# A change to a kernel

A Trainium2 kernel in Tile. Each change is traced through the code before it is run; then its result is given, and at the end why.

## The inputs

From the reference program:

~~~python
D_MODEL = 1024
BATCH = 1
SEQ = 256
DEPTH = 2
N_A_LAYERS = DEPTH // 2
N_B_LAYERS = DEPTH - N_A_LAYERS
N_SUBLAYERS = 3
GLA_HEADS = 4
GLA_DK = D_MODEL // 2 // GLA_HEADS
GLA_DV = D_MODEL // GLA_HEADS
GLA_GATE_RANK = 16
GLA_TAU = 16.0
GLA_CHUNK = 64
MLA_HEADS = 8
QK_NOPE = 128
QK_ROPE = 64
V_HEAD = 128
KV_LORA = 256
Q_LORA = 384
ROPE_THETA = 10000.0
Q_BLOCK = 128
D_FF = 2816
EPS = 1e-6
MAX_POS_OFFSET = 1024
kernel_name = 'gla_mla_yoco_hybrid'
_drawn_inputs = setup_inputs
def setup_inputs(seed: int = 0) -> dict:
    key = jax.random.key(seed)
    ks = jax.random.split(key, 24)
    D = D_MODEL
    f32 = jnp.float32
    def w(k, shape, fan_in):
        return jax.random.normal(k, shape, f32) * fan_in ** -0.5
    def gain(k, shape):
        return 1.0 + 0.1 * jax.random.normal(k, shape, f32)
    def bias(k, shape):
        return 0.01 * jax.random.normal(k, shape, f32)
    gla_in_cols = 2 * GLA_HEADS * GLA_DK + 2 * GLA_HEADS * GLA_DV + GLA_GATE_RANK
    offsets = jax.random.randint(ks[2], (BATCH, 1), 0, MAX_POS_OFFSET, dtype=jnp.int32)
    return {
        'x': jax.random.normal(ks[0], (BATCH, SEQ, D), f32),
        'c': jax.random.normal(ks[1], (BATCH, D), f32),
        'positions': offsets + jnp.arange(SEQ, dtype=jnp.int32)[None, :],
        'cond_w': w(ks[3], (DEPTH, D, 3 * N_SUBLAYERS * D), D),
        'cond_b': bias(ks[4], (DEPTH, 3 * N_SUBLAYERS * D)),
        'norm_g': gain(ks[5], (DEPTH, N_SUBLAYERS, 2, D)),
        'ffn_w_gu': w(ks[6], (DEPTH, 2, D, 2 * D_FF), D),
        'ffn_w_down': w(ks[7], (DEPTH, 2, D_FF, D), D_FF),
        'gla_w_in': w(ks[8], (N_A_LAYERS, D, gla_in_cols), D),
        'gla_w_gate_up': w(ks[9], (N_A_LAYERS, GLA_GATE_RANK, GLA_HEADS * GLA_DK), GLA_GATE_RANK),
        'gla_b_gate': 0.1 * jax.random.normal(ks[10], (N_A_LAYERS, GLA_HEADS * GLA_DK), f32),
        'gla_g_out': gain(ks[11], (N_A_LAYERS, GLA_DV)),
        'gla_w_out': w(ks[12], (N_A_LAYERS, GLA_HEADS * GLA_DV, D), GLA_HEADS * GLA_DV),
        'kv_g_in': gain(ks[13], (D,)),
        'kv_cond_w': w(ks[14], (D, 2 * D), D),
        'kv_cond_b': bias(ks[15], (2 * D,)),
        'mla_w_kv_a': w(ks[16], (D, KV_LORA + QK_ROPE), D),
        'mla_g_kv': gain(ks[17], (KV_LORA,)),
        'mla_w_kv_b': w(ks[18], (KV_LORA, MLA_HEADS * (QK_NOPE + V_HEAD)), KV_LORA),
        'mla_w_dq': w(ks[19], (N_B_LAYERS, D, Q_LORA), D),
        'mla_g_q': gain(ks[20], (N_B_LAYERS, Q_LORA)),
        'mla_w_uq': w(ks[21], (N_B_LAYERS, Q_LORA, MLA_HEADS * (QK_NOPE + QK_ROPE)), Q_LORA),
        'mla_w_out': w(ks[22], (N_B_LAYERS, MLA_HEADS * V_HEAD, D), MLA_HEADS * V_HEAD),
    }
def setup_inputs(seed=0):
    import zlib
    import numpy as np
    out = dict(_drawn_inputs(seed))
    spreads = {}
    factors = {'kv_cond_b': 8.0, 'mla_g_q': 4.422}
    for name, (base, spread) in spreads.items():
        noise = np.random.default_rng([zlib.crc32(name.encode()), seed]).standard_normal(out[name].shape)
        drawn = base * np.exp(spread * noise) if base else spread * noise
        out[name] = __import__('jax').numpy.asarray(drawn.astype(out[name].dtype))
    for name, factor in factors.items():
        out[name] = (out[name] * factor).astype(out[name].dtype)
    return out
~~~

## The kernel

This version passes the check below. Parts that the changes do not touch are left out, as marked.

~~~python
from contextlib import ExitStack
import heapq
import numpy as np
import concourse.bass as bass
import concourse.tile as tile
from concourse import mybir
from concourse._compat import with_exitstack
F32 = mybir.dt.float32
F32R = mybir.dt.float32r
BF16 = mybir.dt.bfloat16
U8 = mybir.dt.uint8
I32 = mybir.dt.int32
AF = mybir.ActivationFunctionType
ALU = mybir.AluOpType
AX = mybir.AxisListType
P = 128
D = 1024
KT = D // P
NFF = 11
EPS = 1e-6
NEG = -3.0e38
TAU = 16.0
FFN, GLA, MLA = 0, 1, 2
SUBS = [(0, 0, FFN), (0, 1, GLA), (0, 2, FFN), (1, 0, FFN), (1, 1, MLA), (1, 2, FFN)]
LAGS = [10.2799, 7.2443, 9.4799, 6.9606, 4.9599, -4.7389]
CAPS = [32, 28, 26, 31, 30, 31]
CHAIN = -2.2125
SPLIT = [-2.0349, 10.708, -3.7217, -4.1519, 3.4987, -4.2215]
LOAD = 4.1553
SPANS = [74.4236, 65.0, 142.1562, 97.1863, 50.9282, 86.2791]
COND = 18.33
KV_SHIFT = 12.14
AT_ONCE = -1000.0
OPENING = -940.0
PATIENCE = 0.405
NW, NRAW, NCRAW = 34, 4, 4
class Op:
    __slots__ = ("idx", "eng", "fn", "cost", "preds", "succ", "left", "ready", "key", "tiles", "first",
                 "start", "end", "cap", "urgent", "prev", "table", "banks")
class Order:
    LATENCY = {
        "dma": {"scalar": 2.0, "vector": 5.0, "tensor": 1.0},
        "tensor": {"tensor": 0.0, "scalar": 0.2, "vector": 0.2},
        "scalar": {"tensor": 0.27, "scalar": 0.15, "vector": 0.145},
        "vector": {"tensor": 0.256, "scalar": 0.17, "vector": 0.13, "gpsimd": 0.2},
        "gpsimd": {"vector": 0.06},
        "loads": {"vector": 3.0},
    }
    TABLE = {AF.Exp: 1, AF.Ln: 2, AF.Silu: 3, AF.Sin: 4}
    WRITES = ("out", "accum_out", "ap", "dst")
    def __init__(self, tc):
        self.tc, self.nc = tc, tc.nc
        self.ops = []
        self.h = 0
        self.pos = [0.0, 0.0]
        self.off = None
        self.at = None
        self.shift = 0.0
        self.sub = 0
        self.task = None
        self.cap = None
        self.along = self.queue = None
        self.last = {}
        self.hist = {}
        self.tags = {}
        self.tile_tag = {}
        self.tile_ops = {}
    def tile(self, pool, shape, dt, name, tag, bufs):
        t = pool.tile(list(shape), dt, name=name, tag=tag, bufs=bufs)
        self.tags[tag] = bufs
        self.tile_tag[t.tensor.name] = tag
        return t
    class Engine:
        def __init__(self, order, name):
            self.order, self.name = order, name
        def __getattr__(self, method):
            return lambda *args, **kw: self.order.note(self.name, method, args, kw)
    def engine(self, name):
        return Order.Engine(self, name)
    @staticmethod
    def region(ap):
        dims = list(ap.ap)
        step = dims[0][0]
        lo = ap.offset % step if step else ap.offset
        hi = lo + sum(s * (n - 1) for s, n in dims[1:] if s > 0) + 1
        p0 = ap.offset // step if step else 0
        if str(ap.space).endswith(bass.MemoryType.PSUM):
            lo, hi = lo // 512 * 512, -(-hi // 512) * 512
        return p0, p0 + dims[0][1], lo, hi
    def cost(self, eng, method, outs, ins, kw):
        o = outs[0]
        n = 1
        for d in o.shape[1:]:
            n *= d
        psum = any(str(i.space).endswith(bass.MemoryType.PSUM) for i in ins)
        if method == "dma_start":
            src = kw["in_"]
            return max(0.1, n * o.shape[0] * 4 / 360e3)
        if eng == "tensor":
            if method == "transpose":
                return 0.109
            if ins[0].dtype == F32R:
                return n / 2400.0 + 0.003 if n >= 256 else 0.213
            return max(n, 64) * 4 / 2400.0 + 0.005
        if eng == "scalar":
            ptr = sum(1 for k in ("scale", "bias") if isinstance(kw.get(k), bass.AP))
            return 0.833e-3 * n + (0.05 if psum else 0.092) + 0.093 * ptr + (0.09 if "accum_out" in kw else 0.0)
        if eng == "gpsimd":
            return (0.464 + 0.165 * (n - 1)) if kw.get("op") == ALU.pow else 0.05 + 1e-3 * n
        ptr = 0.06 if any(isinstance(kw.get(k), bass.AP) for k in ("scalar", "scalar1", "scalar2")) \
            and (method == "tensor_scalar" or not psum) and method != "tensor_tensor_reduce" else 0.0
        if method in ("tensor_copy", "tensor_scalar", "memset") and not psum \
                and not str(o.space).endswith(bass.MemoryType.PSUM) and n > 1:
            return 0.521e-3 * n + 0.068 + ptr
        if method == "tensor_reduce":
            n = 1
            for d in ins[0].shape[1:]:
                n *= d
        if psum and method in ("tensor_reduce", "tensor_tensor", "copy_predicated"):
            return 1.042e-3 * n + 0.068
        return 1.042e-3 * n + ptr + (0.125 if psum else 0.068) + (0.07 if method == "tensor_tensor_reduce" else 0.0)
    def note(self, eng, method, args, kw):
        nc = self.nc
        names = {"matmul": ("out", "lhsT", "rhs"), "memset": ("ap", "constant")}.get(method, ("out", "in_"))
        kw = dict(zip(names, args), **kw)
        outs = [v for k, v in kw.items() if k in self.WRITES and isinstance(v, bass.AP)]
        ins = [v for k, v in kw.items() if k not in self.WRITES and isinstance(v, bass.AP)]
        op = Op()
        op.idx = len(self.ops)
        op.eng = {"sync": "dma", "gpsimd": "loads"}[eng] if method == "dma_start" else eng
        op.fn = lambda: getattr(getattr(nc, eng), method)(**kw)
        op.table = self.TABLE.get(kw.get("func")) if eng == "scalar" else None
        op.cost = self.cost(eng, method, outs, ins, kw)
        h = self.h
        if self.at is not None:
            op.key = self.at
        else:
            op.key = self.pos[h] + LAGS[self.sub] * h + self.shift
            if eng == "tensor":
                self.pos[h] += op.cost
        if self.off is not None:
            op.key += self.off
        elif op.eng in ("dma", "loads"):
            op.key += LOAD
        elif eng != "tensor":
            op.key += CHAIN
        op.urgent = self.off is None or self.off == AT_ONCE
        op.cap = self.cap
        op.preds, op.tiles, op.first, op.prev, op.banks = {}, [], [], None, set()
        seen = set()
        for aps, write in ((ins, False), (outs, True)):
            for ap in aps:
                if str(ap.space).endswith(bass.MemoryType.DRAM):
                    continue
                name = ap.tensor.name
                r = self.region(ap)
                if eng != "tensor" and str(ap.space).endswith(bass.MemoryType.PSUM):
                    op.banks.update((name, b) for b in range(r[2], r[3], 512))
                hist = self.hist.setdefault(name, [])
                keep = []
                for e in hist:
                    (q, qr, qw) = e
                    if qr[0] < r[1] and r[0] < qr[1] and qr[2] < r[3] and r[2] < qr[3] and q is not op:
                        if write or qw:
                            op.preds[q.idx] = q
                        if write and r[0] <= qr[0] and qr[1] <= r[1] and r[2] <= qr[2] and qr[3] <= r[3]:
                            continue
                    keep.append(e)
                keep.append((op, r, write))
                self.hist[name] = keep
                if name in self.tile_tag and name not in seen:
                    seen.add(name)
                    if name not in self.tile_ops:
                        self.tile_ops[name] = 0
                        op.first.append(name)
                    self.tile_ops[name] += 1
                    op.tiles.append(name)
        if self.along is not None:
            self.tile_ops[self.along] = 0
            op.first.append(self.along)
        if method == "memset" and outs[0].tensor.name in self.tile_tag and self.ops:
            q = self.ops[-1]
            op.preds[q.idx] = q
        if self.queue is not None:
            q = self.last.get(self.queue)
            if q is not None:
                op.preds.setdefault(q.idx, q)
                op.prev = q
            self.last[self.queue] = op
        op.succ = []
        for q in op.preds.values():
            q.succ.append(op)
        op.left = len(op.preds)
        op.ready = 0.0
        self.ops.append(op)
    @staticmethod
    def latency(a, b):
        if b.eng in ("dma", "loads"):
            return 1.25
        if a.eng == "dma" and a.key < OPENING:
            return 1.0
        return Order.LATENCY[a.eng].get(b.eng, 0.2)
    def issue(self):
        engines = ("tensor", "scalar", "vector", "gpsimd", "dma", "loads")
        free = dict.fromkeys(engines, 0.0)
        pending = {e: [] for e in engines}
        avail = {e: [] for e in engines}
        slots = {t: [0.0] * n for t, n in self.tags.items()}
        wait = {t: [] for t in self.tags}
        left = dict(self.tile_ops)
        last = dict.fromkeys(left, 0.0)
        for op in self.ops:
            if op.left == 0:
                heapq.heappush(pending[op.eng], (0.0, op.key, op.idx, op))
        order = []
        table = None
        bank = {}
        while True:
            best = None
            for e in engines:
# ... lines 221 to 224 left out
                else:
                    continue
                if best is None or t < best[0]:
                    best = (t, e)
            if best is None:
                break
            t, e = best
            while pending[e] and pending[e][0][0] <= t + 1e-9:
                _, k, i, op = heapq.heappop(pending[e])
                heapq.heappush(avail[e], (k, i, op))
            if not avail[e]:
                continue
            free[e] = t
# ... lines 238 to 240 left out
            for n in op.first:
                tag = self.tile_tag[n]
                need[tag] = need.get(tag, 0) + 1
            for tag, c in need.items():
                s = slots[tag]
                c += max(0, self.tags[tag] - op.cap) if op.cap is not None and tag == "w" else 0
                if len(s) < c:
                    blocked = (tag, None)
# ... lines 249 to 252 left out
            if blocked:
                if blocked[1] is None:
                    wait[blocked[0]].append(op)
                else:
                    heapq.heappush(pending[e], (blocked[1], k, i, op))
                continue
            after = 0.0
            for b in op.banks:
                q = bank.get(b)
                if q is not None and q.eng != e:
                    after = max(after, q.end + self.latency(q, op))
            if after > t + 1e-9:
                heapq.heappush(pending[e], (after, k, i, op))
                continue
            if op.cost > 0.5 and not op.urgent:
                soon = [p for p in pending[e] if p[3].urgent and p[0] <= t + PATIENCE]
                if soon:
                    heapq.heappush(avail[e], (k, i, op))
# ... lines 271 to 273 left out
            for n in op.first:
                slots[self.tile_tag[n]].pop(0)
            if op.table is not None and op.table != table:
                table, t = op.table, t + 1.28
            op.start, op.end = t, t + op.cost
            free[e] = op.end
            for b in op.banks:
                bank[b] = op
            order.append(op)
            for n in op.tiles:
                left[n] -= 1
                tag = self.tile_tag[n]
                first = 1.25 if tag in ("raw", "craw") else 0.27
                last[n] = max(last[n], op.end + (2.0 if e == "dma" else first))
                if left[n] == 0:
                    tag = self.tile_tag[n]
                    slots[tag].append(last[n])
                    slots[tag].sort()
                    for w in wait[tag]:
                        heapq.heappush(pending[w.eng], (max(w.ready, last[n]), w.key, w.idx, w))
                    wait[tag] = []
            for q in op.succ:
                q.left -= 1
                q.ready = max(q.ready, op.end + (0.0 if q.prev is op else self.latency(op, q)))
                if q.left == 0:
                    heapq.heappush(pending[q.eng], (q.ready, q.key, q.idx, q))
        if len(order) != len(self.ops):
            stuck = {t: len(w) for t, w in wait.items() if w}
            raise RuntimeError(f"no order: {len(order)} of {len(self.ops)} issued, waiting {stuck} at {t:.1f}")
        order.sort(key=lambda o: (o.start, o.idx))
        place = {o.idx: i for i, o in enumerate(order)}
        assert all(place[i] < place[o.idx] for o in order for i in o.preds)
        self.end = max(o.end for o in order)
        prev = {}
        for op in order:
            ins = op.fn().ins
            for tag in {self.tile_tag[n] for n in op.first}:
                if tag in prev and prev[tag].engine != ins.engine:
                    self.tc.add_manual_dep(
# ... lines 313 to 316 left out
class Pair:
    def __init__(self, banks):
        self.banks = banks
    def __getitem__(self, at):
        rows, cols = at
        n = cols.start // 512
        return self.banks[n][rows, cols.start - 512 * n:cols.stop - 512 * n]
def _cody_waite():
    two_pi = 2.0 * np.pi
    parts, rest = [], two_pi
    for _ in range(3):
        m, e = np.frexp(rest)
        part = np.ldexp(np.floor(m * 256.0) / 256.0, e)
        parts.append(float(np.float32(part)))
        rest -= part
    parts.append(float(np.float32(rest)))
    return parts
@with_exitstack
def trunk_kernel(ctx: ExitStack, tc: tile.TileContext, a: dict, out: bass.AP):
    order = Order(tc)
    class nc:
        vector, scalar, tensor = order.engine("vector"), order.engine("scalar"), order.engine("tensor")
        gpsimd, sync = order.engine("gpsimd"), order.engine("sync")
    PSUM = bass.MemoryType.PSUM
    const = ctx.enter_context(tc.tile_pool(name="const", bufs=1))
    pool = ctx.enter_context(tc.tile_pool(name="pool", bufs=1))
    small = ctx.enter_context(tc.tile_pool(name="small", bufs=8))
    psum = ctx.enter_context(tc.tile_pool(name="psum", bufs=2, space=PSUM))
    def wtile(name, dt=F32, shape=(P, 1024)):
        return order.tile(pool, shape, dt, name, "w", NW)
    def raw_tile(tag="raw", bufs=NRAW):
        return order.tile(pool, [P, 1024], F32, tag, tag, bufs)
    def yt():
        return Pair([order.tile(psum, [P, 512], F32, "y", f"y{order.h}", 2) for _ in range(2)])
    def ut():
        return order.tile(psum, [P, 512], F32, "u", f"u{order.h}", 1)
    def tt():
        return order.tile(psum, [P, 512], F32, "t", f"t{order.h}", 1)
    def st(n=8, name="st"):
        return order.tile(small, [P, n], F32, name, f"s{n}", 12)
    warm = const.tile([P, 8], F32, name="warm")
    nc.vector.memset(warm, 0.0)
    nc.scalar.activation(out=warm, in_=warm, func=AF.Silu)
    order.at = -2000.0
    x_sb = [const.tile([P, D], F32, name=f"x{h}") for h in range(2)]
    cact = const.tile([P, D], F32, name="cact")
    crow = const.tile([8, P], F32, name="crow")
    nc.sync.dma_start(out=crow, in_=a["c"].rearrange("o (k p) -> (o k) p", k=8))
    nc.sync.dma_start(out=x_sb[0], in_=a["x"][0])
    NCOL = a["cols"].shape[1]
    cols = const.tile([P, NCOL], F32, name="cols")
    for o, n in ((0, 24), (144, 16)):
        nc.gpsimd.dma_start(out=cols[:, o:o + n], in_=a["cols"][:, o:o + n])
    order.at = -900.0
    for o, n in ((24, 120), (160, NCOL - 160)):
        nc.sync.dma_start(out=cols[:, o:o + n], in_=a["cols"][:, o:o + n])
    order.at = None
    for o in [72 * l + 24 * b + 8 for l in range(2) for b in range(3)] + [248]:
        nc.vector.tensor_scalar(out=cols[:, o:o + 8], in0=cols[:, o:o + 8], scalar1=1.0, scalar2=None, op0=ALU.add)
    C_CB, C_NG, C_KB, C_KG, C_GO, C_GQ, C_GKV = 0, 144, 240, 256, 264, 266, 269
    ident = const.tile([P, P], F32, name="ident")
    nc.gpsimd.memset(ident, 1.0)
    nc.gpsimd.affine_select(out=ident, in_=ident, pattern=[[-1, P]], compare_op=ALU.is_equal,
                            fill=0.0, base=0, channel_multiplier=1)
    junks = [const.tile([P, D], BF16, name=f"junk{i}") for i in range(2)]
    mhalf = const.tile([P, 8], F32, name="mhalf")
    nc.gpsimd.memset(mhalf, -0.5)
    epsilon = const.tile([P, 1], F32, name="epsilon")
    nc.vector.memset(epsilon, EPS)
    def busy(t, n):
        for i in range(n):
            nc.tensor.matmul(t[:, i % 4 * P:(i % 4 + 1) * P], ident, ident, start=True, stop=True)
    t = tt()
    busy(t, 6)
    nc.tensor.transpose(out=t[:, 0:8], in_=crow, identity=ident[0:8, 0:8])
    ccol = const.tile([P, 8], F32, name="ccol")
    nc.scalar.activation(out=ccol, in_=t[:, 0:8], func=AF.Silu)
    for b in range(2):
        t = tt() if b == 0 else ut()
        for i in range(4):
            c = 4 * b + i
            nc.tensor.transpose(out=t[:, i * P:(i + 1) * P], in_=ccol[:, c:c + 1].broadcast_to([P, P]), identity=ident)
        nc.scalar.copy(out=cact[:, b * 512:(b + 1) * 512], in_=t)
    busy(yt().banks[0], 5)
    L = {}
    def late_constants():
        tril = L["tril"] = const.tile([P, P], F32, name="tril")
        after = L["after"] = const.tile([P, P], F32, name="after")
        ind = L["ind"] = const.tile([P, 2], F32, name="ind")
        nc.gpsimd.memset(tril, 1.0)
        nc.gpsimd.affine_select(out=tril, in_=tril, pattern=[[1, P]], compare_op=ALU.is_ge,
                                fill=0.0, base=0, channel_multiplier=-1)
        nc.gpsimd.memset(tril[0:64, 64:128], 0.0)
        nc.gpsimd.memset(after, 1.0)
        nc.gpsimd.affine_select(out=after, in_=after, pattern=[[-1, P]], compare_op=ALU.is_gt,
                                fill=0.0, base=0, channel_multiplier=1)
        nc.gpsimd.memset(after[64:128, 0:64], 0.0)
        nc.gpsimd.memset(ind, 0.0)
        nc.gpsimd.memset(ind[0:64, 0:1], 1.0)
        nc.gpsimd.memset(ind[64:128, 1:2], 1.0)
        for name, m in (("tril_r", tril), ("after_r", after)):
            L[name] = const.tile([P, P], F32R, name=name)
            nc.vector.tensor_copy(out=L[name], in_=m)
        keep = L["keep"] = const.tile([P, 4, P], U8, name="keep")
        for h in range(4):
            nc.vector.tensor_copy(out=keep[:, h, :], in_=tril)
        causal = L["causal"] = const.tile([P, P], F32, name="causal")
        nc.gpsimd.memset(causal, 0.0)
        nc.gpsimd.affine_select(out=causal, in_=causal, pattern=[[-1, P]], compare_op=ALU.is_ge,
                                fill=NEG, base=0, channel_multiplier=1)
        wgate = L["wgate"] = const.tile([P, 512], F32, name="wgate")
        nc.gpsimd.memset(wgate, 0.0)
        nc.sync.dma_start(out=wgate[0:17, :], in_=a["gate_w"])
    cos_sb, sin_sb = [], []
    def rope_tables():
        invf = const.tile([P, 32], F32, name="invf")
        nc.sync.dma_start(out=invf, in_=a["inv_freq"].to_broadcast([P, 32]))
        c1, c2, c3, c4 = _cody_waite()
        magic = 12582912.0
        big = 4096.0
        for h in range(2):
            pi = st(1, "posi").bitcast(I32)
            nc.sync.dma_start(out=pi, in_=a["pos"][h])
            pf = st(1, "posf")
            nc.vector.tensor_copy(out=pf, in_=pi)
            r = const.tile([P, 32], F32, name=f"rot{h}")
            nc.vector.tensor_scalar(out=r, in0=invf, scalar1=pf, scalar2=None, op0=ALU.mult)
            k = const.tile([P, 32], F32, name=f"rotk{h}")
            for mul in (big, 1.0):
                nc.vector.tensor_scalar(out=k, in0=r, scalar1=float(1.0 / (2.0 * np.pi * mul)),
                                        scalar2=magic, op0=ALU.mult, op1=ALU.add)
                nc.vector.tensor_scalar(out=k, in0=k, scalar1=magic, scalar2=None, op0=ALU.subtract)
                for cc in (c1, c2, c3, c4):
                    nc.vector.scalar_tensor_tensor(out=r, in0=k, scalar=-cc * mul, in1=r,
                                                   op0=ALU.mult, op1=ALU.add)
            pi_f = float(np.nextafter(np.float32(np.pi), np.float32(0)))
            nc.vector.tensor_scalar(out=r, in0=r, scalar1=pi_f, scalar2=-pi_f, op0=ALU.min, op1=ALU.max)
            sn = const.tile([P, 32], F32, name=f"sin{h}")
            cs = const.tile([P, 32], F32, name=f"cos{h}")
            nc.scalar.activation(out=sn, in_=r, func=AF.Sin)
            nc.scalar.activation(out=k, in_=r, func=AF.Abs)
            nc.vector.tensor_scalar(out=k, in0=k, scalar1=-1.0, scalar2=float(np.pi / 2),
                                    op0=ALU.mult, op1=ALU.add)
            nc.scalar.activation(out=cs, in_=k, func=AF.Sin)
            cos_sb.append(cs)
            sin_sb.append(sn)
    cache = {}
    def split(src, width, name):
        hi = wtile(f"{name}h", F32R, (P, width))
        lo = wtile(f"{name}l", F32R, (P, width))
        order.off, order.cap = SPLIT[order.sub], CAPS[order.sub]
        order.along, order.queue = lo.tensor.name, "split"
        nc.scalar.copy(out=hi, in_=src)
        order.along = order.queue = None
        nc.vector.tensor_tensor(out=lo, in0=src, in1=hi, op=ALU.subtract)
        order.off = order.cap = None
        return hi, lo
    def weights(key, src, widths):
        if key not in cache:
            got = []
            for t, w in enumerate(widths):
                raw = raw_tile()
                order.queue = "load"
                nc.sync.dma_start(out=raw[:, :w], in_=src[t])
                order.queue = None
                got.append(split(raw[:, :w], w, "w"))
            cache[key] = got
        return cache.pop(key) if order.h else cache[key]
    def mm3(dst, xh, xl, wh, wl, first, last):
        nc.tensor.matmul(dst, xh, wh, start=first, stop=False)
        nc.tensor.matmul(dst, xh, wl, start=False, stop=False)
        nc.tensor.matmul(dst, xl, wh, start=False, stop=last)
    mods = {}
    ready = {}
    def cond_pair(key, src, dests, first=None):
        if key not in mods:
            mods[key] = const.tile([P, 16 if key == "kv" else 24], F32, name=f"mods_{key}")
        for t, (dc, bc) in enumerate(dests):
            v = raw_tile("craw", NCRAW)
            was = order.at
            if first is not None:
                order.at = first + t
            nc.sync.dma_start(out=v, in_=src[t])
            order.at = was
            nc.vector.tensor_tensor_reduce(out=v, in0=v, in1=cact, scale=1.0, scalar=cols[:, bc:bc + 1],
                                           op0=ALU.mult, op1=ALU.add, accum_out=mods[key][:, dc:dc + 1])
    def times_gain(key, j, n, g):
        m = mods[key][:, 8 + j:8 + j + n]
        nc.vector.tensor_tensor(out=m, in0=m, in1=cols[:, g + j:g + j + n], op=ALU.mult)
    def cond_ss(s):
        layer, sub, _ = SUBS[s]
        o = C_CB + layer * 72 + sub * 24
        g = C_NG + (layer * 3 + sub) * 16
        for j in range(8):
            yield lambda j=j: cond_pair(s, a["cond"][layer, sub * 12 + j], [(j, o + j), (8 + j, o + 8 + j)])
        def fin():
            times_gain(s, 0, 8, g)
            ready[("ss", s)] = (mods[s][:, 8:16], mods[s][:, 0:8])
        yield fin
    def cond_kv():
        for j in range(8):
            yield lambda j=j: cond_pair("kv", a["kv_cond"][j], [(j, C_KB + j), (8 + j, C_KB + 8 + j)])
        def fin():
            times_gain("kv", 0, 8, C_KG)
            ready["kv"] = (mods["kv"][:, 8:16], mods["kv"][:, 0:8])
        yield fin
# ... lines 523 to 545 left out
    def conditioning(tasks, span):
        start = order.pos[0]
        for i, task in enumerate(tasks):
            order.at, order.off = start + span * i / len(tasks), COND
            order.task = (start, i / len(tasks))
            task()
        order.task = None
        order.at = order.off = None
    def rstd(dst, ss, n=1):
        v = st(n, "var")
        nc.vector.tensor_scalar(out=v, in0=ss, scalar1=EPS, scalar2=None, op0=ALU.add)
        nc.gpsimd.tensor_tensor(out=dst, in0=v, in1=mhalf[:, :n], op=ALU.pow)
    def x_rstd(x):
        s2 = st(2, "ss2")
        for n in range(2):
            c = slice(n * 512, (n + 1) * 512)
            nc.scalar.activation(out=junks[order.h][:, c], in_=x[:, c], func=AF.Square, scale=1.0 / 32.0,
                                 accum_out=s2[:, n:n + 1])
        v = st(1, "var")
        nc.vector.tensor_scalar(out=v, in0=s2[:, 0:1], scalar1=s2[:, 1:2], scalar2=EPS, op0=ALU.add, op1=ALU.add)
        r = st(1, "rs")
        nc.gpsimd.tensor_tensor(out=r, in0=v, in1=mhalf[:, :1], op=ALU.pow)
        return r
    def post(h, y, gp, dst=None):
# ... lines 570 to 575 left out
        for n in range(2):
            c = slice(n * 512, (n + 1) * 512)
            nc.vector.scalar_tensor_tensor(out=x[:, c], in0=z[:, c], scalar=r, in1=x[:, c],
                                           op0=ALU.mult, op1=ALU.add)
            if dst is not None:
                nc.sync.dma_start(out=dst[:, c], in_=x[:, c])
    HL = 2
    XS = 2
    HI = [0, 1]
    def to_hilo(src32, hi, lo, act=False):
        if act:
            nc.scalar.copy(out=hi, in_=src32)
        else:
            nc.vector.tensor_copy(out=hi, in_=src32)
        nc.vector.tensor_tensor(out=lo, in0=src32, in1=hi, op=ALU.subtract)
    def pre(h, mod, keep=False):
# ... lines 592 to 601 left out
        for b in range(2):
            t = tt() if b == 0 else ut()
            for i in range(4):
                c = 4 * b + i
                nc.tensor.transpose(out=t[:, i * P:(i + 1) * P], in_=xs[:, c * P:(c + 1) * P], identity=ident)
            for i in range(4):
                c = 4 * b + i
                if b == 0:
                    nc.scalar.activation(out=h32[:, c, :], in_=t[:, i * P:(i + 1) * P], func=AF.Identity,
                                         scale=sc[:, c:c + 1], bias=sh[:, c:c + 1])
                else:
# ... lines 613 to 622 left out
    def transposed(src, n, hi, lo, gain=None):
        for b in range((n + 3) // 4):
            cs = range(4 * b, min(4 * b + 4, n))
            t = tt()
            for i, c in enumerate(cs):
                nc.tensor.transpose(out=t[:, i * P:(i + 1) * P], in_=src[:, c * P:(c + 1) * P], identity=ident)
            if gain is None:
                w = len(cs) * P
                nc.scalar.copy(out=hi[:, 4 * b:4 * b + len(cs), :], in_=t[:, :w])
                nc.vector.tensor_tensor(out=lo[:, 4 * b:4 * b + len(cs), :], in0=t[:, :w],
                                        in1=hi[:, 4 * b:4 * b + len(cs), :], op=ALU.subtract)
            else:
                for i, c in enumerate(cs):
                    nc.scalar.activation(out=hi[:, c, :], in_=t[:, i * P:(i + 1) * P], func=AF.Copy,
                                         scale=gain(c))
                    nc.vector.scalar_tensor_tensor(out=lo[:, c, :], in0=t[:, i * P:(i + 1) * P],
                                                   scalar=gain(c), in1=hi[:, c, :],
                                                   op0=ALU.mult, op1=ALU.subtract)
    def project_out(key, name, src_hi, src_lo, y):
        for j in range(4):
            ws = weights((key, j), a[name][j], [1024, 1024])
            for t in range(2):
                k = 2 * j + t
                for n in range(2):
                    c = slice(n * 512, (n + 1) * 512)
                    mm3(y[:, c], src_hi[:, k, :], src_lo[:, k, :], ws[t][0][:, c], ws[t][1][:, c],
                        k == 0, k == KT - 1)
    NS = 4
    first = {}
    class Sides:
        def __init__(self, tiles, h):
            self.tiles, self.h = tiles, h
        def __getitem__(self, at):
            k = at[1]
            return self.tiles[k // 4][:, k % 4, self.h, :]
    def start():
        o = C_CB
        both = (P, 4, 2, P)
        xT = [wtile("xT", F32, both) for _ in range(2)]
        def normed(h):
            order.h = h
            xs = wtile("xs")
            v, r = st(1, "var"), st(1, "rs")
            order.at = (-600.0, -580.0)[h]
            nc.vector.tensor_tensor_reduce(out=xs, in0=x_sb[h], in1=x_sb[h], scale=1.0 / D, scalar=epsilon,
                                           op0=ALU.mult, op1=ALU.add, accum_out=v)
            nc.gpsimd.tensor_tensor(out=r, in0=v, in1=mhalf[:, :1], op=ALU.pow)
            for b in range(2):
                c = slice(b * 512, (b + 1) * 512)
                if h == 0:
                    nc.scalar.activation(out=xs[:, c], in_=x_sb[h][:, c], func=AF.Copy, scale=r)
                else:
                    nc.vector.tensor_scalar(out=xs[:, c], in0=x_sb[h][:, c], scalar1=r, scalar2=None, op0=ALU.mult)
            order.at = None
            for b in range(2):
                t = tt() if b == 0 else ut()
                for i in range(4):
                    c = 4 * b + i
                    nc.tensor.transpose(out=t[:, i * P:(i + 1) * P], in_=xs[:, c * P:(c + 1) * P], identity=ident)
                order.at = (-595.0, -575.0)[h]
                nc.scalar.copy(out=xT[b][:, :, h, :], in_=t.rearrange("p (i k) -> p i k", i=4))
                order.at = None
            order.h = 0
        hi = [wtile("hhi", F32R, both) for _ in range(2)]
        lo = [wtile("hlo", F32R, both) for _ in range(2)]
        h32 = [wtile("h32", F32, both) for _ in range(2)]
        hh = [(Sides(hi, h), Sides(lo, h)) for h in range(2)]
        us = []
        m = None
        for k in range(KT):
            if k == 0:
                normed(0)
                order.at = -590.0
            cond_pair(0, a["cond"][0, k], [(k, o + k), (8 + k, o + 8 + k)], -1000.0 + 10 * k)
            times_gain(0, k, 1, C_NG)
            order.at = None
            w = []
            for p in range(2):
                raw = raw_tile()
                order.queue = "load"
                order.at = -1000.0 + 10 * k + 4 + p
                nc.sync.dma_start(out=raw, in_=a["w_start"][k, p])
                order.queue = None
                order.at = (-574.0, -560.0)[p] if k == 0 else None
                w.append(split(raw, 1024, "w"))
                order.at = None
            if k == 0:
                order.at = -995.5
                nc.sync.dma_start(out=x_sb[1], in_=a["x"][1])
                order.at = None
                normed(1)
                for h in range(2):
                    order.h = h
                    y = yt()
                    us.append([ut(), tt(), y.banks[0], y.banks[1]])
                order.h = 0
                order.pos[1] = order.pos[0]
                m = mods[0]
            b, e = k // 4, k % 4
            for h in range(2):
# ... lines 723 to 725 left out
                for dst in (hi, h32):
                    nc.scalar.activation(out=dst[b][:, e, h], in_=xT[b][:, e, h], func=AF.Identity,
                                         scale=m[:, 8 + k:9 + k], bias=m[:, k:k + 1])
                nc.vector.tensor_tensor(out=lo[b][:, e, h], in0=h32[b][:, e, h], in1=hi[b][:, e, h],
# ... lines 730 to 744 left out
    def gated(u, sg=None):
        if sg is None:
            sg = order.tile(pool, [P, 256], F32, "sg", "sg", 3)
        nc.scalar.activation(out=sg, in_=u[:, 0:256], func=AF.Silu)
        nc.vector.tensor_tensor(out=sg, in0=u[:, 256:512], in1=sg, op=ALU.mult)
        return sg
    def ffn(h, s, hh):
        layer, sub, _ = SUBS[s]
        f = 0 if sub == 0 else 1
        hi, lo = hh
        y = yt()
        def down(j, sg):
            ghi = order.tile(pool, [P, 2, P], F32R, "ghi", "ghi", 2)
            glo = order.tile(pool, [P, 2, P], F32R, "glo", "glo", 2)
            transposed(sg, 2, ghi, glo)
            ws = weights(("dn", s, j), a["w_dn"][(layer * 2 + f) * NFF + j], [1024, 1024])
            for n in range(2):
                for t in range(2):
                    c = slice(n * 512, (n + 1) * 512)
                    mm3(y[:, c], ghi[:, t, :], glo[:, t, :], ws[t][0][:, c], ws[t][1][:, c],
                        j == 0 and t == 0, j == NFF - 1 and t == 1)
        due = []
        for j in range(NFF):
            if (h, j) in first:
                due.append((j, first.pop((h, j))))
            else:
                u = ut()
                for q in range(2):
                    ws = weights(("gu", s, j, q), a["w_gu"][((layer * 2 + f) * NFF + j) * 2 + q], [1024, 1024])
                    for t in range(2):
                        wh = ws[t][0].rearrange("p (k n) -> p k n", k=2)
                        wl = ws[t][1].rearrange("p (k n) -> p k n", k=2)
                        for e in range(2):
                            k = q * 4 + t * 2 + e
                            mm3(u, hi[:, k, :], lo[:, k, :], wh[:, e, :], wl[:, e, :], k == 0, k == KT - 1)
                due.append((j, gated(u)))
            while len(due) > 1 or due and j == NFF - 1:
                down(*due.pop(0))
        return y
    states = {}
    def gla(h, s, hh):
        hi, lo = hh
        def column(idx, widths_k, n):
            u = ut()
            k = 0
            for pi, piece in enumerate(a["gla_in"][idx]):
                ws = weights(("gin", idx, pi), piece, [kk * n for kk in widths_k[pi]])
                for (wh, wl), kk in zip(ws, widths_k[pi]):
                    wh = wh.rearrange("p (k n) -> p k n", k=kk)
                    wl = wl.rearrange("p (k n) -> p k n", k=kk)
                    for e in range(kk):
                        mm3(u[:, :n], hi[:, k, :], lo[:, k, :], wh[:, e, :], wl[:, e, :], k == 0, k == KT - 1)
                        k += 1
            return u
# ... lines 799 to 801 left out
        gl = order.tile(small, [P, P], F32, "gl", "gl", 2)
# ... lines 803 to 810 left out
        glT = order.tile(small, [P, P], F32, "glT", "glT", 2)
        nc.vector.tensor_copy(out=glT, in_=t[:, 0:P])
        z = tt()
        nc.tensor.matmul(z, glT, L["wgate"], start=True, stop=True)
# ... lines 815 to 829 left out
        def summed(dst, mask):
            nc.tensor.matmul(dst, mask, lah, start=True, stop=False)
            nc.tensor.matmul(dst, mask, lal, start=False, stop=True)
# ... lines 833 to 843 left out
            nc.tensor.matmul(dec_ps[:, 2 * hd:2 * hd + 2], la[:, hd * P:(hd + 1) * P], L["ind"], start=True, stop=True)
# ... lines 845 to 929 left out
    def rope(dst, src, cs, sn, nh):
        cb = cs.rearrange("p (o d) -> p o d", o=1).broadcast_to([P, nh, 32])
        sb = sn.rearrange("p (o d) -> p o d", o=1).broadcast_to([P, nh, 32])
        t = wtile("rt", F32, (P, 2, nh, 32))
        x1, x2 = src[:, :, 0:32], src[:, :, 32:64]
        nc.vector.tensor_tensor(out=dst[:, :, 0:32], in0=x1, in1=cb, op=ALU.mult)
        nc.vector.tensor_tensor(out=t[:, 0], in0=x2, in1=sb, op=ALU.mult)
        nc.vector.tensor_tensor(out=dst[:, :, 32:64], in0=x1, in1=sb, op=ALU.mult)
        nc.vector.tensor_tensor(out=t[:, 1], in0=x2, in1=cb, op=ALU.mult)
        nc.vector.tensor_tensor(out=dst[:, :, 0:32], in0=dst[:, :, 0:32], in1=t[:, 0], op=ALU.subtract)
        nc.vector.tensor_tensor(out=dst[:, :, 32:64], in0=dst[:, :, 32:64], in1=t[:, 1], op=ALU.add)
    def mla_kv(h, xn):
# ... lines 942 to 953 left out
        kvs["krT", h] = const.tile([P, 2, P], F32, name=f"krT{h}")
# ... lines 955 to 1001 left out
    def mla(h, s, hh):
# ... lines 1003 to 1019 left out
        r = st(1, "rsq")
        nc.gpsimd.tensor_tensor(out=r, in0=v1, in1=mhalf[:, :1], op=ALU.pow)
        nc.vector.tensor_scalar(out=cq, in0=cq, scalar1=r, scalar2=None, op0=ALU.mult)
        qhi = wtile("qhi", F32R, (P, 3, P))
        qlo = wtile("qlo", F32R, (P, 3, P))
        transposed(cq, 3, qhi, qlo, gain=lambda c: cols[:, C_GQ + c:C_GQ + c + 1])
        qn_ps = yt()
        for k in range(3):
            ws = weights(("uqn", k), [a["uq_n"][k]], [1024])
# ... lines 1029 to 1047 left out
        for b in range(2):
            t = tt()
            for i in range(4):
                nc.tensor.transpose(out=t[:, i * P:(i + 1) * P], in_=qn[:, (4 * b + i) * P:(4 * b + i + 1) * P],
                                    identity=ident)
            nc.scalar.copy(out=qT[:, 4 * b:4 * b + 4, :], in_=t)
        t = tt()
        for i in range(4):
            nc.tensor.transpose(out=t[:, i * P:(i + 1) * P], in_=qr[:, 1, i * P:(i + 1) * P], identity=ident)
        nc.scalar.copy(out=qrT, in_=t)
        ohi, olo = wtile("ahi", F32R, (P, 8, P)), wtile("alo", F32R, (P, 8, P))
        nb = h + 1
        for g in range(2):
            pr = wtile("pr", F32, (P, 4, nk))
            for gg in range(nb):
# ... lines 1063 to 1079 left out
                for i in range(per):
                    nc.scalar.activation(out=pr[:, gg * per + i, :], in_=sv[:, i, :], func=AF.Exp, scale=scale,
                                         bias=mx[:, i:i + 1], accum_out=sm[:, i:i + 1])
                nc.vector.reciprocal(out=sm[:, :per], in_=sm[:, :per])
# ... lines 1084 to 1087 left out
            for kb in range(nb):
                t = tt()
                for i in range(4):
                    nc.tensor.transpose(out=t[:, i * P:(i + 1) * P], in_=pr[:, i, kb * P:(kb + 1) * P], identity=ident)
                nc.scalar.copy(out=pT[:, kb], in_=t)
            o = tt()
            for i in range(4):
                hd = 4 * g + i
                for kb in range(nb):
                    nc.tensor.matmul(o[:, i * P:(i + 1) * P], kvs["v", kb][:, hd * P:(hd + 1) * P], pT[:, kb, i, :],
                                     start=(kb == 0), stop=(kb == nb - 1))
            nc.scalar.copy(out=ohi[:, 4 * g:4 * g + 4, :], in_=o)
            nc.vector.tensor_tensor(out=olo[:, 4 * g:4 * g + 4, :], in0=o, in1=ohi[:, 4 * g:4 * g + 4, :],
                                    op=ALU.subtract)
        y = yt()
        project_out("mout", "mla_out", ohi, olo, y)
        return y
    def half(h):
        order.h = h
        for s, (layer, sub, kind) in enumerate(SUBS):
            order.sub = s
            if h == 0:
                tasks = list(cond_gate(s))
                if s + 1 < len(SUBS):
                    tasks += cond_ss(s + 1)
                if s == 3:
                    tasks += cond_kv()
                conditioning(tasks, SPANS[s])
                if s == 0:
                    late_constants()
                if s == 2:
                    rope_tables()
            if s == 0:
                hh = begin[h]
            else:
                hh, xn = pre(h, ready[("ss", s)], s == 3)
                if s == 3:
                    kv_x = xn
            if kind == MLA:
                order.shift = KV_SHIFT
                mla_kv(h, kv_x)
                order.shift = 0.0
            y = {FFN: ffn, GLA: gla, MLA: mla}[kind](h, s, hh)
            post(h, y, ready[("gp", s)], out[h] if s == len(SUBS) - 1 else None)
    begin = start()
    half(0)
    half(1)
    order.issue()
def _pieces(w, kts, col0, n):
    k = w.shape[0] // P
    v = w[:, col0:col0 + n].reshape(k, P, n).transpose(1, 0, 2)
    res, o = [], 0
    for kk in kts:
        res.append(np.ascontiguousarray(v[:, o:o + kk]).reshape(P, kk * n))
        o += kk
    return res
def _halves(v):
    return np.ascontiguousarray(np.swapaxes(v.reshape(*v.shape[:-1], 2, 1024), -2, -3))
def _layout(i):
    L = {}
# ... lines 1148 to 1159 left out
    def col(v):
        return np.asarray(v).reshape(-1, P).T
    L["cols"] = np.ascontiguousarray(np.concatenate(
        [col(i["cond_b"]), col(i["norm_g"]), col(i["kv_cond_b"]), col(i["kv_g_in"]), col(i["gla_g_out"]),
         col(i["mla_g_q"]), col(i["mla_g_kv"])], axis=1))
# ... lines 1165 to 1191 left out
def kernel(**inputs):
    import concourse.bacc as bacc
    from concourse.bass_utils import run_bass_kernel_spmd
    L = _layout({k: np.asarray(v) for k, v in inputs.items()})
    nc = bacc.Bacc("TRN2", target_bir_lowering=False, num_devices=1)
    arrays, a = {}, {}
    for name, v in L.items():
        arrays[f"in_{name}"] = v
        a[name] = nc.dram_tensor(f"in_{name}", v.shape, mybir.dt.from_np(v.dtype), kind="ExternalInput").ap()
    out = nc.dram_tensor("out", (2, P, D), F32, kind="ExternalOutput").ap()
# ... lines 1202 to 1211 left out
~~~

## The check

Each version is built for the chip and then run in the instruction-level simulator with its race detector on. The run must end, and the outputs must be finite and agree with the reference within bounds. A version can fail by a data race, a semaphore race, a deadlock, NaN or inf, wrong values, a read of memory that it has not written, or a refusal by the build. The simulator fills memory that was never written with NaN and refuses most reads of bytes that still belong to an earlier tile. Tile gives a tile its slot at its first write; tiles of one tag take their slots in the order in which the code first writes them, while other ready work may be reordered; a deadlock over slots is found when the kernel is built. The race detector takes semaphore waits and drains, with what follows from them, as order. Queue order serves between TensorE's matmuls and transposes, except in the row-tile case below; on another engine it does not order a compute instruction's write after an earlier compute instruction's read, whatever the distance. It also counts as data races, when nothing orders them, two engines on one PSUM bank and 32-partition quadrant, reads included; two matmuls from different row tiles of one tiling mode into one bank and quadrant; and two Pool instructions in which different Q7 cores both read or both write the same 16 partitions, the cores being counted from each operand's start partition. A wait on an engine's compute instruction covers its earlier compute instructions. Most reads of SBUF or PSUM bytes last written under another tensor's name are refused, padding included.

## Change 1, to the kernel above

~~~diff
--- before.py
+++ after.py
@@ -31,6 +31,7 @@
 COND = 18.33
 KV_SHIFT = 12.14
 AT_ONCE = -1000.0
+BUSY = [4, 1, 3, 9]
 OPENING = -940.0
 PATIENCE = 0.405
 NW, NRAW, NCRAW = 34, 4, 4
@@ -59,7 +60,7 @@
         self.sub = 0
         self.task = None
         self.cap = None
-        self.along = self.queue = None
+        self.along = self.queue = self.after = self.after_eng = None
         self.last = {}
         self.hist = {}
         self.tags = {}
@@ -127,9 +128,9 @@
         ins = [v for k, v in kw.items() if k not in self.WRITES and isinstance(v, bass.AP)]
         op = Op()
         op.idx = len(self.ops)
-        op.eng = {"sync": "dma", "gpsimd": "loads"}[eng] if method == "dma_start" else eng
+        op.eng = {"sync": "dma", "scalar": "loads"}[eng] if method == "dma_start" else eng
         op.fn = lambda: getattr(getattr(nc, eng), method)(**kw)
-        op.table = self.TABLE.get(kw.get("func")) if eng == "scalar" else None
+        op.table = None if op.eng == "loads" else self.TABLE.get(kw.get("func")) if eng == "scalar" else None
         op.cost = self.cost(eng, method, outs, ins, kw)
         h = self.h
         if self.at is not None:
@@ -181,6 +182,8 @@
         if method == "memset" and outs[0].tensor.name in self.tile_tag and self.ops:
             q = self.ops[-1]
             op.preds[q.idx] = q
+        if self.after is not None and eng == self.after_eng:
+            op.preds.setdefault(self.after.idx, self.after)
         if self.queue is not None:
             q = self.last.get(self.queue)
             if q is not None:
@@ -366,7 +369,7 @@
     NCOL = a["cols"].shape[1]
     cols = const.tile([P, NCOL], F32, name="cols")
     for o, n in ((0, 24), (144, 16)):
-        nc.gpsimd.dma_start(out=cols[:, o:o + n], in_=a["cols"][:, o:o + n])
+        nc.scalar.dma_start(out=cols[:, o:o + n], in_=a["cols"][:, o:o + n])
     order.at = -900.0
     for o, n in ((24, 120), (160, NCOL - 160)):
         nc.sync.dma_start(out=cols[:, o:o + n], in_=a["cols"][:, o:o + n])
@@ -387,17 +390,18 @@
         for i in range(n):
             nc.tensor.matmul(t[:, i % 4 * P:(i % 4 + 1) * P], ident, ident, start=True, stop=True)
     t = tt()
-    busy(t, 6)
+    busy(t, BUSY[0])
     nc.tensor.transpose(out=t[:, 0:8], in_=crow, identity=ident[0:8, 0:8])
     ccol = const.tile([P, 8], F32, name="ccol")
     nc.scalar.activation(out=ccol, in_=t[:, 0:8], func=AF.Silu)
+    busy(yt().banks[0], BUSY[1])
     for b in range(2):
         t = tt() if b == 0 else ut()
         for i in range(4):
             c = 4 * b + i
             nc.tensor.transpose(out=t[:, i * P:(i + 1) * P], in_=ccol[:, c:c + 1].broadcast_to([P, P]), identity=ident)
         nc.scalar.copy(out=cact[:, b * 512:(b + 1) * 512], in_=t)
-    busy(yt().banks[0], 5)
+    busy(yt().banks[0], BUSY[2])
     L = {}
     def late_constants():
         tril = L["tril"] = const.tile([P, P], F32, name="tril")
@@ -692,6 +696,7 @@
         for k in range(KT):
             if k == 0:
                 normed(0)
+                busy(yt().banks[0], BUSY[3])
                 order.at = -590.0
             cond_pair(0, a["cond"][0, k], [(k, o + k), (8 + k, o + 8 + k)], -1000.0 + 10 * k)
             times_gain(0, k, 1, C_NG)
@@ -1114,7 +1119,9 @@
                     tasks += cond_kv()
                 conditioning(tasks, SPANS[s])
                 if s == 0:
+                    order.after, order.after_eng = [q for q in order.ops if q.eng == "vector"][-1], "vector"
                     late_constants()
+                    order.after = None
                 if s == 2:
                     rope_tables()
             if s == 0:
~~~

### Trace

1. The hunks in order.
 - `BUSY = [4, 1, 3, 9]`: four counts of dummy matmuls.
 - `self.after = self.after_eng = None`: new state on `Order`.
 - `note`: `dma_start` on `scalar` now maps to the model queue `loads` in place of `gpsimd`; `op.table` is None there.
 - `note`: an extra predecessor when `self.after` is set and the engine matches.
 - The `cols` loads of columns 0:24 and 144:160 go from `nc.gpsimd` to `nc.scalar`.
 - `busy(t, 6)` becomes 4 (tag `t0`); a new `busy` of 1 on a `y0` tile; the old 5 becomes 3 (`y0`).
 - In `start`, at k == 0, `busy(yt().banks[0], 9)` follows `normed(0)` (`y0`).
 - In `half`, the last vector op noted so far becomes a predecessor of the vector ops of `late_constants`.

2. DMA mapping. Does any path hit a missing key? The dictionary holds only `sync` and `scalar`, so a remaining `nc.gpsimd.dma_start` would raise KeyError. All printed `dma_start` calls other than the two changed ones are `nc.sync`. Some lines of `mla_kv`, `gla` and others are left out and are not guessed at. No printed line reaches the missing key.

3. The DMA's path through `note`. `kw` holds `out` and `in_`. `cost` takes its first branch: 128·24·4/360e3 = 0.0341, so 0.1. `op.table` is None, and `kw.get("func")` would have been None anyway. `op.fn` calls the real `scalar.dma_start`. `latency` for a `loads` producer has `vector` at 3.0 and a default of 0.2, so no key is missing. In `issue`, `free`, `pending` and `avail` all have `loads`.

4. Is the DMA legal from ScalarE? The Trainium skill's DMA page gives plain copies issued from ACT as HWDGE. Both sides are F32, so there is no cast, no accumulate and no transpose, the forms with engine restrictions. The destination is 128 partitions of 96 or 64 bytes, far below the descriptor limit. Source and destination are in DRAM and SBUF.

5. Order of `cols`. Writers: columns 0:24 and 144:160 from ScalarE's queue, 24:144 and 160 onward from SP's. These ranges are disjoint. Readers: `cols[:, o:o + 8]` with o = 8 is the +1 add in place, reading 8:16 inside the first load. `cond_pair` reads `cols[:, bc:bc + 1]`, with bc = 0..15 for k = 0..7; `times_gain` reads 144+k. Each comes after its DMA in `hist` and in the emitted order, and Tile places a completion wait. Could the two streams finish in either order and matter? No reader spans a range without a tracked dependence on each writer, so their relative order is irrelevant.

6. ScalarE neighbours. The model treats `loads` as separate from `scalar`, while the chip shares one instruction stream. The loads have no predecessors and start at 0.0 and 0.1, around the first Silu, which waits for the `warm` memset. That memset needs nothing from ScalarE. No cycle can form through the shared stream.

7. `busy(t, 4)`. i = 0..3 writes columns 0:128, 128:256, 256:384, 384:512 of the `t0` bank, all `start=True`. Then `transpose(out=t[:, 0:8], in_=crow ...)` overwrites columns 0:8. Formerly i = 4 rewrote 0:128 and i = 5 wrote 128:256. Only `t[:, 0:8]` is read, and the transpose writes it. Does the change of neighbour matter? A 128-row matmul precedes an 8-row transpose in one bank in both versions; the full array and a 32-row tile are not two row tiles of one tiling mode, and the skill states that matmuls complete in program order. The write into 0:8 therefore lands last.

8. The new `y0` tiles. Call the written banks A (1 matmul), B (3), C (9). Each `yt()` creates a second bank that is never written; a slot comes only at first write, so it takes none, nor does `op.first` list it. `order.h` at each: 0 in the opening, and `normed` ends with `order.h = 0`, so C is tag `y0` too. No new tag or bank arises: t0, t1, u0, u1 take 1 each and y0, y1 take 2 each, 8 banks.

9. Slots of `y0`, two of them. A takes one and B the other; C needs one back. A has one access, so `left` reaches 0 at its end and the slot returns 0.27 later. B returns after its third matmul. C takes a slot, issues i = 0..8 (columns i % 4), and returns it. Then the start's real `y.banks[0]` and `y.banks[1]` take both. Could a real bank overtake C and starve it? Nothing depends on C's matmuls; if C had to wait, it would be put in `wait["y0"]` and come back on a release without blocking the real work. A, B and C need only `ident`, made early by `gpsimd`. Nothing they hold waits for another tile.

10. Contents of those banks. Could stale junk or `has_written` bits reach the real sums? The printed accumulating groups begin with `start=first`, which overwrites and clears. The start's matmuls into `us` are in left-out lines, but the unchanged version already put junk from `busy` into a `y0` bank ahead of them. No reader of A, B or C exists, so there is no cross-engine pair on them. Later writers of those slots are TensorE first, behind these matmuls in its queue.

11. Keys. C's nine matmuls at 0.218 each add 1.96 to `pos[0]`; the opening's total goes from 11 to 8. Later keys shift by about 1.3 µs and `pos[1]` is copied from `pos[0]`. This can reorder neighbours, but not against `op.preds`; `assert all(place[i] < place[o.idx]` guards it. Whether a shifted order could exhaust the 34 `w` slots cannot be formed here, since slot lines of `issue` are partly left out. The shift is small and uniform for most of the work.

12. The `after` predecessor. `[q for q in order.ops if q.eng == "vector"][-1]` is taken after `conditioning`. The last task is `fin` of `cond_ss(1)`, whose op is `times_gain(1, 0, 8, g)`, a vector `tensor_tensor`. It exists, so no IndexError. The insertion in `note` stands before `for q in op.preds.values(): q.succ.append(op)` and `op.left = len(op.preds)`, so count and successors agree; `setdefault` avoids doubling.

13. Can it close a cycle? It holds back the copies into `tril_r`, `after_r` and the four into `keep`. Their users are in `gla` at s = 1, which follows `pre(h, ready[("ss", 1)])`, and that already needs the same `times_gain`. The conditioning chain itself needs `craw` tiles, `cact` and `cols`, and none of `tril`. So the awaited op never waits for the held ones. `order.after = None` ends the effect before `rope_tables`; `after_eng` left at `"vector"` is inert because the test needs `self.after is not None`.

14. Do the values and orders of the late constants survive? GpSimd memsets and selects are untouched, and `tensor_copy` still depends on them through `hist`. The `wgate` DMA is on `sync`, outside `after_eng`. The local name `after` inside `late_constants` is a tile and does not touch `order.after`.

15. Weighing. No printed line gives a certain fault. The riskiest new access is C's write into a third `y0` tile, closed by `slots[tag].append(last[n])` after the one write of A, and by the absence of readers. The remaining risk is an unseen `gpsimd.dma_start`, or a slot deadlock from the shifted keys. The forecast is that the version passes.

Verdict before the run: it passes the check (chance of passing: 90 in 100).

### Result

The version passed the check. It also gave the right result on a Trainium2 chip.

## Why change 1 passed

A near version deadlocked:

~~~text
DeadlockException: Deadlock detected!
Tile tril_450 (needed by I-2156, InstMemset from kernel.py::132) is waiting for a slot of tag 'tril' (without tag= or offset=, a tile's tag is its name) of pool 'const' (bufs=1); all of that tag's slots are held by tril_211.
Tile after_451 (needed by I-2160, InstMemset from kernel.py::132) is waiting for a slot of tag 'after' (without tag= or offset=, a tile's tag is its name) of pool 'const' (bufs=1); all of that tag's slots are held by after_212.
[cut]
~~~

From that version to this one (the hunks that bear on the fault; 7 others are left out):

~~~diff
--- before.py
+++ after.py
@@ -1125,7 +1120,7 @@
                 conditioning(tasks, SPANS[s])
                 if s == 0:
-                    order.after, order.after_eng = powers[1], "vector"
-                late_constants()
-                order.after = None
+                    order.after, order.after_eng = [q for q in order.ops if q.eng == "vector"][-1], "vector"
+                    late_constants()
+                    order.after = None
                 if s == 2:
                     rope_tables()
~~~

The easiest place to break was the block around `late_constants()`. That function takes tiles from `const`, a pool with `bufs=1`, and each such tile's tag is its name. The line that keeps it right is `if s == 0:`, with the call indented inside it and under `if h == 0:`. It is therefore called once, and every tag is claimed once.

In the near version `late_constants()` stood outside `if s == 0:`, so the loop over `SUBS` would call it for s = 0 to 5, six times. The second call asks for new tiles named `tril` and `after`. The message shows this: `tril_450` waits for the slot held by `tril_211`, and `after_451` for that of `after_212`, both at an `InstMemset`.

`Order` cannot repair this. It records history under `ap.tensor.name`, so the new memset gets no edge from the readers of the old tile, and `const` tiles are absent from `tile_tag`. Likely the second memset was emitted ahead of an access that the old tile still owed; the message does not name that access.

The rule comes from the message: one slot per tag of `const`. The new `order.after` only delays the vector copies, and its target is an op already recorded.

The trace in hindsight. The forecast was right. Steps 12 to 14 decided it: the awaited op exists, counts and successors agree, and the awaited chain needs none of the held copies. Recounted: 9 matmuls at 0.218 give 1.96, the opening goes from 11 to 8, the net growth is 6 matmuls or about 1.3, and PSUM tags take 8 banks. The trace did not count the calls of `late_constants`, the risk that the near run shows. Steps 2, 11 and 13 rested partly on left-out lines. The result settles those doubts: no `gpsimd.dma_start` stopped the build, and the shifted keys found an order without a slot deadlock.

To carry over. When a change edits the lines around a helper that takes tiles from a `bufs=1` pool under fixed names, check from the indentation how often the loop calls it. A hand-written scheduler that tracks tensors by name, and has no record of such tiles' tags and slots (here `const` tiles are absent from `tile_tag`), gives no order between two tiles that share such a slot.
